# A change to a kernel

A Trainium2 kernel in raw Bass. Each change is traced through the code before it is run; then its result is given, and at the end why.

## The inputs

From the reference program:

~~~python
D_MODEL = 1024
BATCH = 1
SEQ = 512
DEPTH = 1
ROPE_THETA = 10000.0
NORM_EPS = 1e-6
Q_BLOCK = 128
DIFF_HEADS = 4
DIFF_HEAD_DIM = 64
DIFF_V_DIM = 2 * DIFF_HEAD_DIM
DIFF_WIDTH = DIFF_HEADS * DIFF_V_DIM
DIFF_QK_COLS = DIFF_HEADS * 2 * DIFF_HEAD_DIM
MLA_HEADS = 4
MLA_NOPE = 128
MLA_ROPE = 64
MLA_V = 128
MLA_Q_RANK = 384
MLA_KV_RANK = 256
MLA_WIDTH = MLA_HEADS * MLA_V
SPLIT_SIZES = (DIFF_QK_COLS, DIFF_QK_COLS, DIFF_WIDTH, DIFF_WIDTH,
               MLA_Q_RANK, MLA_KV_RANK, MLA_ROPE, MLA_WIDTH,
               D_MODEL, D_MODEL)
IN_COLS = sum(SPLIT_SIZES)
GRID_W = 64
CTX_LEN = 256
N_MIXERS = 2
N_HY_LAYERS = (DEPTH + N_MIXERS - 1) // N_MIXERS
N_ML_LAYERS = DEPTH // N_MIXERS
EPS = 1e-6
SHORT_W = 3
HY_EMB_BANDS = 16
HY_EMB_DIM = 1 + 2 * HY_EMB_BANDS
HY_FILTER_WIDTH = 64
HY_MAX_DECAY = math.log(1e-2) / 0.3
HY_MIN_DECAY = math.log(1e-2) / 1.5
ML_INNER = 2 * D_MODEL
ML_HEADS = 4
ML_HEAD_DIM = ML_INNER // ML_HEADS
ML_QKV_BLOCK = 4
def setup_inputs(seed=0):
    out = dict(first_inputs(seed))
    for name, value in second_inputs(seed + 1).items():
        if name != "x":
            out[name + "_2"] = value
    return out
def setup_inputs(seed=0):
    import zlib
    import numpy as np
    out = dict(_drawn_inputs(seed))
    spreads = {}
    factors = {'diff_lambda_q1': 8.0,
     'diff_lambda_k1': 5.835,
     'diff_lambda_q2': 200.0,
     'diff_lambda_k2': 2.683,
     'diff_subln': 4.235,
     'mla_q_norm': 8.0,
     'mla_kv_norm': 8.0,
     'mod_b_2': 3.383,
     'norm_g_2': 8.0,
     'final_g_2': 19.799,
     'hy_b_in_2': 8.0,
     'hy_sc_b_2': 8.0,
     'hy_f_b1_2': 8.0,
     'hy_f_b2_2': 7.698,
     'hy_f_b3_2': 7.082,
     'hy_freq_2': 8.0,
     'hy_b_out_2': 200.0,
     'ffn_conv_b_2': 59.027}
    for name, (base, spread) in spreads.items():
        noise = np.random.default_rng([zlib.crc32(name.encode()), seed]).standard_normal(out[name].shape)
        drawn = base * np.exp(spread * noise) if base else spread * noise
        out[name] = jnp.asarray(drawn.astype(out[name].dtype))
    for name, factor in factors.items():
        out[name] = (out[name] * factor).astype(out[name].dtype)
    return out
~~~

## The kernel

This version passes the check below. Parts that the changes do not touch are left out, as marked.

~~~python
from contextlib import ExitStack
import math
import numpy as np
import concourse.bass as bass
from concourse import mybir
F32 = mybir.dt.float32
BF16 = mybir.dt.bfloat16
F32R = mybir.dt.float32r
I32 = mybir.dt.int32
ALU = mybir.AluOpType
ACT = mybir.ActivationFunctionType
AX = mybir.AxisListType
P = 128
SEQ, D = 512, 1024
TT = SEQ // P
KD = D // P
NORM_EPS = 1e-6
HEADS = 4
HALF = 32
UNITS = 2 * HEADS
Q_RANK, KV_RANK = 384, 256
KQ, KKV = Q_RANK // P, KV_RANK // P
DIFF_SCALE = 64 ** -0.5
MLA_SCALE = 192 ** -0.5
LAMBDA_INIT = 0.8 - 0.6 * math.exp(0.0)
FFN = 2816
KF = FFN // P
ROWS, COLS = SEQ // 64, 64
TAPS = sorted(((r, c) for r in (-1, 0, 1) for c in (-1, 0, 1)), key=lambda t: t != (0, 0))
BANDS = 16
EMB = 1 + 2 * BANDS
FW = 64
RES = 4
NF = SEQ // RES
CH = 256
K_SPEC = (0, 1, 3, 5)
Z_SPEC = (2, 4, 6, 7)
P_BLOCK = (4, 3, 6, 1)
Q_BLOCK = (5, 0, 7, 2)
SLOT = 4096
RING = 3
MASKED = -1e30
# ... lines 43 to 49 stand in the diff
PI_1 = 6.28125
PI_2 = float(np.float32(np.round((TWO_PI - PI_1) * 2 ** 20) / 2 ** 20))
PI_3 = float(np.float32(TWO_PI - PI_1 - PI_2))
ROUNDER = 1.5 * 2.0 ** 23
PI_BELOW = float(np.nextafter(np.float32(math.pi), np.float32(0)))
SMALL = {}
_at = 0
for _name, _n in (("norm_in", KD), ("norm_g1", KD), ("norm_g2", KD), ("q_norm", KQ), ("kv_norm", KKV),
                  ("hy_b_in", 24), ("hy_sc_w", 72), ("hy_sc_b", 24), ("conv_w", 9 * KF), ("conv_b", KF),
                  ("cond", KD), ("mod_b", 4 * KD), ("minus_t", TT), ("ident", P)):
    SMALL[_name] = slice(_at, _at + _n)
    _at += _n
N_SMALL = _at
EARLY = {}
_at = 0
for _name, _n in (("pos_emb", SEQ), ("f_w1", FW), ("f_w2", FW), ("f_w3", FW), ("f_b", 3), ("freq", 1)):
    EARLY[_name] = slice(_at, _at + _n)
    _at += _n
N_EARLY = _at
ROWED = {}
_at = 0
for _name, _n in (("inv_freq", HALF), ("lam", 4 * 64), ("subln", P)):
    ROWED[_name] = slice(_at, _at + _n)
    _at += _n
N_ROWED = _at
(C_DQ, C_DK, C_DV, C_LAT0, C_LAT1, C_DGATE, C_UQ, C_UKV, C_MGATE, C_GD0, C_GD1, C_GM0, C_GM1,
 C_PD, C_PM, C_WO0, C_WO1, C_FOUT, C_HYZ0) = range(19)
C_HYX0 = C_HYZ0 + 4
C_HYO = C_HYX0 + 2
C_UP = C_HYO + 2
C_DOWN = C_UP + KF // 2
DOWN_K = (8, 8, 6)
N_CHUNKS = C_DOWN + 2 * len(DOWN_K)
BY_TOKENS = (C_DQ, C_DK, C_DV, C_LAT0, C_LAT1, C_DGATE, C_MGATE, C_HYO, C_HYO + 1)
LAT_W = (Q_RANK + KV_RANK + 2 * HALF) // 2
PIECE = SLOT // 4
# ... lines 86 to 89 left out
def build_program(nc, x_d, pos_d, stream_d, mod_d, mod_b_d, small_d, early_d, rowed_d, masks_d,
# ... lines 91 to 97 left out
    with ctx:
# ... lines 99 to 115 left out
        x_sb = sb_twice("x_sb", [P, TT, D])
        hT = sb_twice("hT", [P, KD, SEQ])
        ring = sb_twice("ring", [P, RING, SLOT])
        mod_g = sb("mod_g", [P, 2, D])
        row = sb("row", [P, D])
        small = sb("small", [P, N_SMALL])
        pos_sb = sb("pos_sb", [P, TT], I32)
        masks = sb("masks", [P, 2, P], BF16)
        stat = sb("stat", [P, 96])
        sums = sb("sums", [P, 64])
        mod_part = sb("mod_part", [P, 2 * MOD_POOL_COLS])
        modc = sb("modc", [P, 4 * KD])
        arena = sb_twice("arena", [P, 111 * 256], [(256 * a, 256 * b) for a, b in ((0, 44), (54, 70), (70, 111))])
        bank = [ctx.enter_context(nc.psum_tensor(f"bank{i}", [P, 512], F32))[:, :] for i in range(8)]
        def at(kb, n, tiles=None):
            ap = arena[:, int(kb * 256):int(kb * 256) + n]
            return ap if tiles is None else ap.rearrange("p (a b) -> p a b", a=tiles)
        ident = small[:, SMALL["ident"]]
        def sm(name, i, parts=P):
            c = SMALL[name].start + i
            return small[0:parts, c:c + 1]
        qT = at(0, 2048, HEADS)
        kT = at(8, 2048, HEADS)
        dv = at(16, 2048, TT)
        qn = at(24, 2048, HEADS)
        kn = at(32, 2048, HEADS)
        mv = at(40, 2048, TT)
        qrT = at(48, 1024, 2)
        krT = at(52, 512)
        early = at(54, N_EARLY)
        net = [at(57 + 2 * i, 512) for i in range(4)]
        lat = at(54, TT * 704, TT)
        cqT = at(65, KQ * SEQ, KQ)
        ckvT = at(71, KKV * SEQ, KKV)
        roped = [at(75, 2048, TT), at(83, 2048, TT)]
        kr2 = at(83, TT * P, TT)
# ... lines 152 to 158 stand in the diff
        rowed = at(107, N_ROWED)
        cos_t, sin_t, nsin_t = (at(109 + 0.5 * i, 128) for i in range(3))
        probs1 = [at(54, 1280), at(59, 1280)]
        probs2 = at(64, 1280)
        pT = [at(69, 512), at(71, 512)]
        o_sq = at(73, 512, TT)
        o_tok = [at(107, 512, TT), at(109, 512, TT)]
        sgd = at(91, KD * SEQ, KD)
        sgm = at(32, KD * SEQ, KD)
        junk = at(54, D)
        x_norm = at(16, TT * D, TT)
        norm_row = at(48, D)
        wout = [[hT[0:FW, 2 * d + n, :] for n in range(2)] for d in range(2)]
        abs_sum = [hT[:, 4, :], at(52, 512)]
        deltas = hT[:, 6:8, :].rearrange("p a b -> p (a b)")
        bias_row = at(107, D)[0:1, :]
        norm_half = [at(85, 512)[0:1, :], row[0:1, SEQ:D]]
        decay = [at(62 + 2 * i, 512) for i in range(2)]
        def abs_tap(i, d):
            return at((66 if i < 7 else 54) + 2 * d, 512)
        ones_sq = at(109, P)
        z_buf = [at(52, 512), at(107, 512)]
        x1c, vc = at(48, 512), at(50, 512)
        h3T = row[0:FW, 0:SEQ]
        rope_tmp = row[:, SEQ:D]
        fwd_tab = at(75, 1024, 8)
        inv_tab = at(79, 1024, 8)
        minus_tab = mod_part[:].rearrange("p (a b) -> p a b", a=2)
        spec_y, spec_v, spec_bf, spec_cg = (at(83 + 2 * i, 512) for i in range(4))
        spec_m = [at(54, 512), at(56, 512)]
        spec_t = at(109, 512)
        k_ab = at(58, 4096, 4)
        k_cd = at(91, 4096, 4)
        x0c = at(0, KD * SEQ, KD)
        zT = at(16, 4096, 4)
        hy_mid = sb("hy_mid", [P, 24])
# ... lines 195 to 230 left out
        FIRST_GATE = len(pieces)
# ... lines 232 to 285 left out
        def squares_at(name, i):
            if name in ("x1", "x2"):
                return 13 + 2 * i + (name == "x2")
            return {"n1": 1, "lat": 5, "x3": 21, "x4": 25}[name] + i
# ... lines 290 to 299 left out
        def _(sp):
            for m in range(TT):
                sp.dma_start(x_sb[:, m, :], x_d[m * P:(m + 1) * P, :]).then_inc(sem(f"x_in{m}"), 16)
            def load_chunk(c):
# ... lines 304 to 306 left out
                elif before:
# ... lines 308 to 329 left out
        def _(pe):
# ... lines 331 to 419 left out
            def input_chunk(n, width):
                def held_by(m):
                    i = 4 * n + m
                    return ("rope_out", i + 1) if i < 8 else ("in_out", i - 7)
# ... lines 424 to 430 left out
            def turn_roped(t):
                pe.wait_ge(sem("rope_out"), 4 * t + 4)
# ... lines 433 to 443 left out
            turn(0, [kr2[:, m, :] for m in range(TT)]).then_inc(sem("lat_turned"), 1)
            pe.wait_ge(sem("lat_scaled"), 2)
            for i in range(KQ + KKV):
                take((i + 1) % 4, "lat_out", i + 2)
                turn((i + 1) % 4, [lat[:, m, i * P:(i + 1) * P] for m in range(TT)]).then_inc(sem("lat_turned"), 1)
            pe.wait_ge(sem("lat_out"), 1 + KQ)
            chunk_landed(pe, C_UQ)
            for m in range(TT):
                take(4 + m, "qr_out", m + 1)
# ... lines 453 to 466 left out
            pe.wait_ge(sem("qr_out"), TT)
# ... lines 468 to 500 left out
            def fill(u):
# ... lines 502 to 513 left out
                else:
                    pe.wait_ge(sem("piece_low"), FIRST_GATE + u - 4 + 1)
                    low, high = piece_parts(FIRST_GATE + u - 4)
# ... lines 517 to 519 left out
            def values(u):
                latent, h = u >= HEADS, u % HEADS
                p1 = probs1[u % 2]
                def turn_probs(i):
                    b = 5 + i % 2
                    pe.wait_ge(sem("probs_ready"), 4 * u + i + 1)
                    take(b, "pT_out", 4 * u + i + 1)
                    turn(b, [p1[:, OFF[i] + j * P:OFF[i] + (j + 1) * P] for j in range(i + 1)]).then_inc(sem("p_turned"), 1)
                def weigh(i):
                    pe.wait_ge(sem("pT_out"), 4 * u + i + 1)
# ... lines 530 to 532 left out
                    product(bank[7][:, i * P:(i + 1) * P],
                            [(pT[i % 2][:, j * P:(j + 1) * P], v[:, j, h * P:(h + 1) * P])
                             for j in range(i + 1)]).then_inc(sem("pv_done"), 1)
# ... lines 536 to 549 left out
            for u in range(UNITS):
                if u + 1 < UNITS:
# ... lines 552 to 565 left out
            for i in range(12):
                split_tile(FIRST_GATE + 4 + i, x_low, i % 4, "gate_done", "gate_out", i + 1)
                if i == 1:
                    turn_output(UNITS - 1)
                if i in NET_AFTER:
                    net_layer(NET_AFTER.index(i), 4)
            for i in range(2 * KD):
                o = ((qT, kT), (qn, dv))[i // KD]
                d = i % KD
                if d == 0:
                    pe.wait_ge(sem("oT_low"), (HEADS, UNITS)[i // KD])
# ... lines 577 to 584 left out
            pe.wait_ge(sem("mod_dve_done"), MOD_DVE)
# ... lines 586 to 630 left out
            def table(res):
                return res, (fwd_tab[:, res, :], fwd_tab[:, RES + res, :])
            minus_3 = 3, (minus_tab[:, 0, :], minus_tab[:, 1, :])
            def taps_spectrum(c):
# ... lines 635 to 641 left out
                transform(1, [table(2)], even, odd)
                take(0, "spec_read", i + 1)
                transform(0, [table(0)], even, odd)
                take(2, "spec_copied", 2 * i + 2)
                transform(2, [table(1), table(3)], even, odd)
                take(3, "spec_read", i + 1)
                transform(3, [table(1), minus_3], odd, even)
            def z_spectrum(c):
                pe.wait_ge(sem("zT_out"), 2 * c + 2)
                z = lambda res: zT[:, res, c * CH:(c + 1) * CH]
                for b, res in ((1, 2), (0, 0), (3, 3), (2, 1)):
                    take(b, "spec_read", Z_SPEC[c] + 1)
                    transform(b, [table(res)], z, z)
            def turn_normed(tag, src, k, banks):
# ... lines 656 to 661 left out
                turn(b, [src[:, m, k * P:(k + 1) * P] for m in range(TT)]).then_inc(sem(f"{tag}_turned"), 1)
# ... lines 663 to 772 left out
        def _(act):
            def wait(name, count):
                act.wait_ge(sem(name), count)
            def copy(out, in_):
                return nc.scalar.activation(out, in_, ACT.Copy)
            def split_high(p, past=0):
# ... lines 779 to 781 left out
                elif p >= PIECES and not FIRST_HYZ < p < FIRST_HYZ + PIECES:
# ... lines 783 to 801 left out
            nc.scalar.activation(st(CSILU, KD), small[:, SMALL["cond"]], ACT.Silu).then_inc(sem("cond_ready"), 1)
# ... lines 803 to 807 left out
            for i, t in enumerate((sin_t, cos_t)):
# ... lines 809 to 813 left out
            def input_out(i):
# ... lines 815 to 818 left out
                else:
                    c = LAT_W * (i // 4 - 3)
                    copy(lat[:, m, c:c + LAT_W], in_bank(i)[:, 0:LAT_W]).then_inc(sem("in_out"), 1)
# ... lines 822 to 841 left out
            for m in range(TT):
                square(lat[:, m, 0:Q_RANK], SS_L + m, "lat", 2 * m, cqT[:, 0, :])
                square(lat[:, m, Q_RANK:Q_RANK + KV_RANK], SS_L + 4 + m, "lat", 2 * m + 1, cqT[:, 0, :])
# ... lines 845 to 849 left out
            for i in range(1 + KQ + KKV):
                wait("lat_turned", i + 1)
                b = bank[i % 4]
                if i == 0:
                    ins = copy(krT, b)
                elif i <= KQ:
                    ins = nc.scalar.activation(cqT[:, i - 1, :], b, ACT.Identity, scale=sm("q_norm", i - 1))
                else:
                    ins = nc.scalar.activation(ckvT[:, i - 1 - KQ, :], b, ACT.Identity, scale=sm("kv_norm", i - 1 - KQ))
                ins.then_inc(sem("lat_out"), 1)
            for h in range(HEADS):
                wait("latq_done", TT + h + 1)
                copy(qn[:, h, :], bank[4 + h]).then_inc(sem("qn_out"), 1)
            for i in range(8):
                wait("latk_done", i + 1)
                copy((kn, mv)[i // 4][:, i % 4, :], bank[4 + i % 4]).then_inc(sem("latk_out"), 1)
            for b in range(2):
                wait("qr_turned", b + 1)
                copy(qrT[:, b, :], bank[b]).then_inc(sem("qrT_out"), 1)
            for p in range(FIRST_MGATE, FIRST_GATE):
                split_high(p)
            def exps(u):
                latent = u >= HEADS
                base = 32 * (u % 2)
                for a in range(1 if latent else 2):
                    wait("neg_max", scores_at(u) - (not latent and a == 0))
                    if a == 0 and u >= 2:
                        wait("p_turned", 4 * (u - 1))
                    if a == 1 and u >= 1:
                        wait("probs_ready", 4 * u)
                    for i in range(TT):
                        b, c = score_place(a, i)
                        n = (i + 1) * P
                        p = (probs2 if a else probs1[u % 2])[:, OFF[i]:OFF[i] + n]
                        nc.scalar.activation(p, bank[b][:, c:c + n], ACT.Exp, bias=sums[:, base + 4 * a + i:base + 4 * a + i + 1],
                                             scale=MLA_SCALE if latent else DIFF_SCALE,
# ... lines 886 to 893 stand in the diff
                    n = 4 * u + i
                    wait("p_turned", n + 1)
                    if n >= 2:
                        wait("pv_done", n - 1)
                    copy(pT[i % 2][:, 0:(i + 1) * P], bank[5 + i % 2][:, 0:(i + 1) * P]).then_inc(sem("pT_out"), 1)
            def output_out(u):
                wait("o_turned", u + 1)
                high, whole = (qn, dv) if u >= HEADS else (qT, kT)
                copy(whole[:, u % HEADS, :], bank[6])
                copy(part(high[:, u % HEADS, :]), bank[6]).then_inc(sem("oT_out"), 1)
            exps(0)
            fill_out(0)
            for u in range(UNITS):
                if u + 1 < UNITS:
                    exps(u + 1)
                    fill_out(u + 1)
                probs_out(u)
                if u == 3:
                    wait("fill_out", 4)
                    nc.scalar.activation(mgate, mgate, ACT.Silu).then_inc(sem("mgate_ready"), 1)
                if u:
                    output_out(u - 1)
                if u >= 2:
                    split_high(FIRST_GATE + u - 2)
            act.dma_start(early, early_d).then_inc(sem("early_in"), 16)
            split_high(FIRST_GATE + 6)
            split_high(FIRST_GATE + 7)
            wait("mod_pool_done", MOD_POOL)
            for i in range(12):
                if i - 2 in NET_AFTER:
                    net_out(NET_AFTER.index(i - 2))
                split_high(FIRST_GATE + 8 + i)
                wait("gate_done", i + 1)
                dst = sgd[:, 4 + i, :] if i < 4 else sgm[:, i - 4, :]
                nc.scalar.activation(dst, bank[i % 4], ACT.Sigmoid).then_inc(sem("gate_out"), 1)
                if i == 1:
                    output_out(UNITS - 1)
                if i == 2:
                    nc.scalar.activation(sgd[:, 0:4, :], sgd[:, 0:4, :], ACT.Sigmoid).then_inc(sem("sgd_ready"), 1)
            act.dma_start(norm_row, rows_d[0:1, :].partition_broadcast(P).rearrange("p a d -> p (a d)")).then_inc(sem("norm_row_in"), 16)
            wait("o_ready", UNITS)
            wait("mod_spilled", 16 * MOD_POOL // 2)
            act.dma_start(mod_back, mod_spill_d).then_inc(sem("mod_back_in"), 16)
            act.dma_start(deltas, deltas_d.partition_broadcast(P).rearrange("p a d -> p (a d)")).then_inc(sem("deltas_in"), 16)
            wait("gate_done", 12)
            for m in range(TT):
                act.dma_start(x_sb[:, m, :], x_d[m * P:(m + 1) * P, :]).then_inc(sem(f"x_in{m}"), 16)
            for p in range(FIRST_PD + 4, FIRST_PD + 8):
                split_high(p)
            act.dma_start(mod_part[:], tables_d[:, 2048:2304]).then_inc(sem("tables_in"), 16)
            wait("deltas_in", 16)
            def decay_out(i):
                if i >= 2:
                    wait("taps_scaled", i - 1)
                n, t = i // 4, i % 4
                nc.scalar.activation(decay[i % 2], deltas[:, n * 512:n * 512 + 512], ACT.Exp,
                                     scale=sm("minus_t", t)).then_inc(sem("decay_ready"), 1)
            def abs_out(i):
                n, t = i // 4, i % 4
                if t == 0:
                    wait("taps_fixed", n + 1)
                else:
                    wait("taps_scaled", i + 1)
                if i == 7:
                    wait("squares_done", squares_at("x2", 3))
                elif i:
                    wait("abs_step", i)
                for d in range(2):
                    nc.scalar.activation(abs_tap(i, d), taps(d, n)[:, t, :], ACT.Abs).then_inc(sem("abs_ready"), 1)
            def modg_copy(j):
                wait("modg_done", j + 1)
                copy(mod_g[:, j // 2, (j % 2) * 512:(j % 2) * 512 + 512], bank[2]).then_inc(sem("modg_out"), 1)
            def square_x1(m):
                wait("wo_out", TT + m + 1)
                square(x_sb[:, m, :], SS + m, "x1", m)
            def square_x2(m):
                wait("x2_ready", m + 1)
                act.dma_start(spill_d[m * P:(m + 1) * P, :], x_sb[:, m, :]).then_inc(sem("x_spilled"), 16)
                square(x_sb[:, m, :], SS2 + m, "x2", m)
            decay_out(0)
            decay_out(1)
            for j in range(4):
                modg_copy(j)
                if j < 3:
                    abs_out(j)
                    decay_out(2 + j)
            wait("modc_done", 4)
            act.dma_start(at(75, 2048), tables_d[:, 0:2048]).then_inc(sem("tables_in"), 16)
            act.dma_start(bias_row, rows_d[3:4, :]).then_inc(sem("bias_in"), 16)
            for m in range(TT):
# ... lines 984 to 1104 left out
            up_step(0)
            up_step(1)
            with nc.scalar.Fori(0, 13, 4) as past:
                for t in range(4):
                    up_step(2 + t, past)
            for j in range(18, KF):
                up_step(j)
            hid_high_out(KF - 2)
            silu(KF)
            hid_high_out(KF - 1)
            for p in range(FIRST_DOWN + 4, len(pieces)):
                split_high(p)
            for m in range(TT):
                wait("down_out", 4 + m + 1)
                square(x_sb[:, m, :], SS_L + m, "x4", m, x4_squares)
        @block.gpsimd
        def _(pool):
            steps = [0]
            def wait(name, count):
                pool.wait_ge(sem(name), count)
            def link(ins):
                steps[0] += 1
                ins.then_inc(sem("pool_step"), 1)
                pool.wait_ge(sem("pool_step"), steps[0])
            def rsqrt(dst, src, n, width, name):
                link(nc.gpsimd.tensor_scalar(st(dst, n), st(src, n), 1.0 / width, NORM_EPS, ALU.mult, ALU.add))
                nc.gpsimd.tensor_tensor(st(dst, n), st(dst, n), st(MHALF, n), ALU.pow).then_inc(sem(name), 1)
            link(nc.gpsimd.memset(st(MHALF, 4), -0.5))
            nc.gpsimd.memset(st(ONE), 1.0).then_inc(sem("one_ready"), 1)
            nc.gpsimd.memset(mod_g[:], 0.0).then_inc(sem("mod_g_clear"), 1)
            for m in range(TT):
                wait("squares_done", squares_at("n1", m))
                rsqrt(RS + m, SS + m, 1, D, "roots")
            wait("mod_g_clear", 1)
            pool.dma_start(mod_g[0:1, :, :].rearrange("p a b -> p (a b)"), mod_b_d).then_inc(sem("mod_b_in"), 16)
            C = MOD_POOL_COLS
# ... lines 1141 to 1148 stand in the diff
                wait("squares_done", squares_at("lat", 7))
                rsqrt(RS_L, SS_L, 4, Q_RANK, "roots")
                rsqrt(RS_L + 4, SS_L + 4, 4, KV_RANK, "roots")
            def head_roots(h):
# ... lines 1153 to 1159 stand in the diff
            for j in range(MOD_POOL):
                w = modw_pool[j % 2]
                wait(f"modw_pool_in{j % 2}", 16 * (j // 2 + 1))
                link(nc.gpsimd.tensor_tensor(w, w, cb, ALU.mult))
                for n in (4, 2):
                    link(nc.gpsimd.tensor_tensor(w[:, 0:n, :], w[:, 0:n, :], w[:, n:2 * n, :], ALU.add))
                if j % 2 == 0 and j:
                    wait("mod_spilled", 16 * j // 2)
                nc.gpsimd.tensor_tensor(mod_part[:, j % 2 * C:(j % 2 + 1) * C], w[:, 0, :], w[:, 1, :],
                                        ALU.add).then_inc(sem("mod_pool_done"), 1)
                wait("mod_pool_done", j + 1)
                if j % 2:
                    pool.dma_start(mod_spill_d[:, (j - 1) * C:(j + 1) * C], mod_part[:]).then_inc(sem("mod_spilled"), 16)
                if j + 2 < MOD_POOL:
                    load_pool(j + 2)
                if j == ROOTS_AFTER[0]:
                    latent_roots()
# ... lines 1177 to 1184 stand in the diff
            chunk_landed(pool, C_FOUT)
            fout = chunk(C_FOUT)[0:FW, :]
            for d, op in ((0, ALU.add), (1, ALU.subtract)):
                nc.gpsimd.tensor_tensor(hT[0:FW, 2 * d:2 * d + 2, :].rearrange("p a b -> p (a b)"), fout[:, 0:D],
                                        fout[:, D:2 * D], op).then_inc(sem("wout_ready"), 1)
            def subtract(low, high):
                return nc.gpsimd.tensor_tensor(part(low), low, part(high), ALU.subtract)
            def split_low(p, past=0):
                wait("piece_high", past + (p + 1))
                subtract(*piece_parts(p)).then_inc(sem("piece_low"), 1)
            def hid_low_out(j):
                wait("hid_high", j + 1)
                subtract(hid[:, j, :], hid_high(j)).then_inc(sem("hid_low"), 1)
            def z_product(c):
                wait("hyz_conv", 2 * c + 2)
                if c == 0:
                    wait("norm_done", 2)
                if c == 1:
                    wait("bias_in_taps", 2)
                if c >= 2:
                    wait("z_turned", c - 1)
                nc.gpsimd.tensor_tensor(z_buf[c % 2], x1c, vc, ALU.mult).then_inc(sem("z_ready"), 1)
            def y_low_out(k):
                wait("y_high", k + 1)
                subtract(x0c[:, k, :], y_high(k)).then_inc(sem("y_low"), 1)
            for m in range(TT):
                wait("squares_done", squares_at("x1", m))
                rsqrt(RS + m, SS + m, 1, D, "x_rs")
                wait("squares_done", squares_at("x2", m))
                rsqrt(RS2 + m, SS2 + m, 1, D, "x2_rs")
                if m == 0:
                    split_low(FIRST_HYZ)
                if m < TT - 1:
                    split_low(FIRST_HYZ + m + 1)
            for i in range(16):
                if i and i % 2 == 0:
                    z_product(i // 2 - 1)
                split_low(FIRST_HYZ + PIECES + i)
            z_product(7)
            for i in range(4):
                split_low(FIRST_HYX + PIECES + i)
            for k in range(4):
                split_low(FIRST_HYO + k)
# ... lines 1228 to 1230 left out
            for p in range(FIRST_HYO + PIECES, FIRST_UP + 2):
                split_low(p)
# ... lines 1233 to 1235 left out
            split_low(FIRST_UP + 2)
            split_low(FIRST_UP + 3)
            def up_step(j, past=0):
                split_low(FIRST_UP + 2 * j + 4, 2 * past)
# ... lines 1240 to 1244 left out
                split_low(FIRST_UP + 2 * j + 5, 2 * past)
# ... lines 1246 to 1254 left out
            for p in range(FIRST_DOWN + 4, len(pieces)):
                split_low(p)
# ... lines 1257 to 1260 left out
        def _(dve):
            steps = [0]
            V = nc.vector
            def wait(name, count):
                dve.wait_ge(sem(name), count)
            def link(ins):
                steps[0] += 1
                ins.then_inc(sem("dve_step"), 1)
                dve.wait_ge(sem("dve_step"), steps[0])
            def split_low(p):
                wait("piece_high", p + 1)
                low, high = piece_parts(p)
                V.tensor_tensor(part(low), low, part(high), ALU.subtract).then_inc(sem("piece_low"), 1)
# ... lines 1274 to 1289 left out
            for k in range(KD):
# ... lines 1291 to 1293 left out
                if k % 2:
                    split_low(k // 2)
            wait("input_split", 2 * KD)
            wait("rowed_in", 16)
            wait("pos_in", 16)
            ang = nsin_t
            posf = sums[:, 0:TT]
            link(V.tensor_copy(posf, pos_sb[:]))
            for m in range(TT):
                ins = V.tensor_scalar(ang[:, m * HALF:(m + 1) * HALF], rowed[:, ROWED["inv_freq"]], posf[:, m:m + 1], None, ALU.mult)
            link(ins)
            for i, t in enumerate((sin_t, cos_t)):
                wrap(t, ang, rope_tmp[:, 0:128], i).then_inc(sem("angle_ready"), 1)
            wait("rope_table", 1)
            wait("angle_ready", 2)
            link(V.tensor_scalar(nsin_t, sin_t, -1.0, None, ALU.mult))
            lam = rowed[:, ROWED["lam"]].rearrange("p (a b c) -> p a b c", a=2, b=2)
            prod = rope_tmp[:, 0:128].rearrange("p (a c) -> p a c", a=2)
            link(V.tensor_tensor(prod, lam[:, :, 0, :], lam[:, :, 1, :], ALU.mult))
            V.tensor_reduce(sums[:, 62:64], prod, AX.X, ALU.add).then_inc(sem("lambda_sums"), 1)
            def net_layer(i):
                wait("net_done", i + 1)
                if i:
                    wait("net_out", i)
                fb = early[0:FW, EARLY["f_b"]][:, i:i + 1]
                a, k, r = net[2][0:FW, :], net[3][0:FW, :], net[1][0:FW, :]
                V.tensor_scalar(a, bank[4][0:FW, :], fb, early[0:FW, EARLY["freq"]], ALU.add, ALU.mult).then_inc(sem("net_read"), 1)
                wait("net_read", i + 1)
                wrap(r, a, k, 0).then_inc(sem("net_angle"), 1)
            def mod_chunk(j):
                C = MOD_DVE_COLS
                wait("modw_dve_in", 16 * (j + 1))
                acc = mod_g[:].rearrange("p a b -> p (a b)")[:, j * C:(j + 1) * C]
                w = modw_dve
                for k in range(KD):
                    ins = V.scalar_tensor_tensor(out=acc, in0=w[:, k, :], scalar=st(CSILU + k), in1=acc, op0=ALU.mult, op1=ALU.add)
                    if k < KD - 1:
                        link(ins)
                ins.then_inc(sem("mod_dve_done"), 1)
            def table(t, m, groups, halves):
# ... lines 1334 to 1371 stand in the diff
            for s, (a, n) in enumerate(((0, Q_RANK), (Q_RANK, KV_RANK))):
# ... lines 1373 to 1381 stand in the diff
            for m in range(TT):
                g = dgate[:, m, :].rearrange("p (h c) -> p h c", h=HEADS)
                V.scalar_tensor_tensor(out=g, in0=g, scalar=1.0 - LAMBDA_INIT, in1=sub, op0=ALU.mult,
                                       op1=ALU.mult).then_inc(sem("dgate_ready"), 1)
            for p in range(FIRST_MGATE, FIRST_GATE):
                split_low(p)
            def maxima(u):
                latent = u >= HEADS
                base, maps = 32 * (u % 2), 1 if latent else 2
                wait("scores_done", scores_at(u))
                def maximum(a, i):
                    b, c = score_place(a, i)
                    o = base + 16 + 4 * a + i
                    return V.tensor_reduce(sums[:, o:o + 1], bank[b][:, c:c + (i + 1) * P], AX.X, ALU.max)
                def negate(a):
                    V.tensor_scalar(sums[:, base + 4 * a:base + 4 * a + 4], sums[:, base + 16 + 4 * a:base + 20 + 4 * a],
                                    -(MLA_SCALE if latent else DIFF_SCALE), None, ALU.mult).then_inc(sem("neg_max"), 1)
                for i in range(TT):
                    ins = maximum(0, i)
                if not latent:
                    ins = maximum(1, 1)
                link(ins)
                negate(0)
                if not latent:
                    for i in (0, 2, 3):
                        ins = maximum(1, i)
                    link(ins)
                    negate(1)
            def combine(u):
                base = 32 * (u % 2)
                wait("exp_out", exps_before(u) + 4)
                r1, ratio = sums[:, base + 24:base + 28], sums[:, base + 28:base + 32]
                if u >= HEADS:
                    for i in range(TT):
                        V.reciprocal(r1[:, i:i + 1], sums[:, base + 8 + i:base + 9 + i]).then_inc(sem("probs_ready"), 1)
                    return
                weighted = sums[:, base + 16:base + 20]
                V.reciprocal(r1, sums[:, base + 8:base + 12])
                link(V.tensor_scalar(weighted, sums[:, base + 8:base + 12], st(NLAM), None, ALU.mult))
                wait("exp_out", exps_before(u + 1))
                link(V.reciprocal(ratio, sums[:, base + 12:base + 16]))
                link(V.tensor_tensor(ratio, ratio, weighted, ALU.mult))
                for i in range(TT):
                    s = slice(OFF[i], OFF[i] + (i + 1) * P)
                    V.scalar_tensor_tensor(out=probs1[u % 2][:, s], in0=probs2[:, s], scalar=ratio[:, i:i + 1],
                                           in1=probs1[u % 2][:, s], op0=ALU.mult, op1=ALU.add).then_inc(sem("probs_ready"), 1)
            def output(u):
                base = 32 * (u % 2)
                o = o_tok[u % 2]
                wait("pv_done", 4 * u + 4)
                if u >= 2:
                    wait("o_turned", u - 1)
                r1 = sums[:, base + 24:base + 28].unsqueeze(2).broadcast_to([P, TT, P])
                V.tensor_tensor(o, bank[7].rearrange("p (a b) -> p a b", a=TT), r1, ALU.mult).then_inc(sem("o_read"), 1)
                wait("o_read", u + 1)
                if u < HEADS:
                    link(V.tensor_tensor(o_sq, o, o, ALU.mult))
                    c = SS_H + 4 * (u % 2)
                    V.tensor_reduce(st(c, 4), o_sq, AX.X, ALU.add).then_inc(sem("o_ss"), 1)
            def gate_output(u):
                h, o = u % HEADS, o_tok[u % 2]
                if u < HEADS:
                    wait("roots", TT + 2 + u + 1)
                    r = st(RS_H + 4 * (u % 2), 4).unsqueeze(2).broadcast_to([P, TT, P])
                    link(V.tensor_tensor(o, o, r, ALU.mult))
                    g = dgate
                else:
                    wait("mgate_ready", 1)
                    g = mgate
                V.tensor_tensor(o, o, g[:, :, h * P:(h + 1) * P], ALU.mult).then_inc(sem("o_ready"), 1)
            def split_output(u):
                high, low = ((qn, dv) if u >= HEADS else (qT, kT))
                high, low = high[:, u % HEADS, :], low[:, u % HEADS, :]
                wait("oT_out", u + 1)
# ... lines 1456 to 1462 stand in the diff
                if u:
                    gate_output(u - 1)
                if u + 1 < UNITS:
                    combine(u + 1)
                output(u)
# ... lines 1468 to 1479 stand in the diff
                    net_layer(NET_AFTER.index(p - FIRST_GATE - 8))
            wait("gate_out", 12)
            wait("sgd_ready", 1)
            for d in range(KD):
                wait("merge_done", d + 1)
# ... lines 1485 to 1495 stand in the diff
                wait("modc_read", 1)
                for s, name in enumerate(("norm_g1", "norm_g2")):
                    c = modc[:, (2 * s + 1) * KD:(2 * s + 2) * KD]
                    ins = V.scalar_tensor_tensor(out=c, in0=c, scalar=1.0, in1=small[:, SMALL[name]], op0=ALU.add, op1=ALU.mult)
                ins.then_inc(sem("modc_ready"), 1)
            def add_abs(i):
                n, t = i // 4, i % 4
                a, both = abs_sum[n], abs_tap(i, 0)
                wait("abs_ready", 2 * i + 2)
                ins = V.tensor_tensor(both if t else a, both, abs_tap(i, 1), ALU.max)
                if t:
                    link(ins)
                    ins = V.tensor_tensor(a, a, both, ALU.add)
                ins.then_inc(sem("abs_step"), 1)
                wait("abs_step", i + 1)
            def bias_tap(n):
                s = slice(n * 512, n * 512 + 512)
                wait("norm_done", n + 1)
                V.tensor_copy(norm_half[n], bank[NORM_BANK[n]][0:1, :]).then_inc(sem("norm_read"), 1)
                wait("norm_read", n + 1)
                link(V.tensor_tensor(bias_row[:, s], bias_row[:, s], norm_half[n], ALU.mult))
                wait("taps_scaled", 4 * n + 4)
                tap0 = taps(0, n)[0:1, 0, :]
                V.tensor_tensor(tap0, tap0, bias_row[:, s], ALU.add).then_inc(sem("bias_in_taps"), 1)
            wait("norm_row_in", 16)
            link(V.tensor_tensor(hy_mid[:], small[:, SMALL["hy_b_in"]],
                                 small[:, SMALL["hy_sc_w"].start + 24:SMALL["hy_sc_w"].start + 48], ALU.mult))
            V.tensor_tensor(hy_mid[:], hy_mid[:], small[:, SMALL["hy_sc_b"]], ALU.add).then_inc(sem("mid_ready"), 1)
            def add_wo(i):
                n, m = i // TT, i % TT
                s = slice(n * 512, n * 512 + 512)
                wait(f"x_in{m}", 32)
                wait("wo_done", i + 1)
                V.tensor_tensor(x_sb[:, m, s], x_sb[:, m, s], bank[i % 2], ALU.add).then_inc(sem("wo_out"), 1)
            def scale_taps(i):
                wait("taps_done", i + 1)
# ... lines 1532 to 1589 left out
                ins.then_inc(sem("dve_step"), 1)
                return steps[0]
            def after(n):
                dve.wait_ge(sem("dve_step"), n)
# ... lines 1594 to 1614 left out
            def pointwise(c, beside):
# ... lines 1616 to 1631 left out
                groups = step(V.tensor_tensor(u[:, 1], u[:, 1], bf[:, 0], ALU.add))
# ... lines 1633 to 1636 left out
                after(groups)
# ... lines 1638 to 1762 left out
            def conv_step(j, past=0):
# ... lines 1764 to 1767 left out
                src = bank[2 * j % 8].rearrange("p (r c) -> p r c", c=COLS)
                for t, (dr, dc) in enumerate(TAPS):
# ... lines 1770 to 1773 left out
                    else:
                        dve.wait_ge(sem("tap_added"), 8 * past + (8 * j + t))
                        part_out = out[:, max(0, -dr):ROWS - max(0, dr), max(0, -dc):COLS - max(0, dc)]
                        part_in = src[:, max(0, dr):ROWS + min(0, dr), max(0, dc):COLS + min(0, dc)]
# ... lines 1778 to 1830 left out
def kernel(**inputs):
# ... lines 1832 to 1912 left out
    arrays = {
        "x_in": a["x"][0], "pos_in": np.ascontiguousarray(a["positions"][0].reshape(TT, P).T.astype(np.int32)),
        "weights_in": stream, "mod_w_in": mod, "mod_b_in": a["mod_b_2"][:, by_use[4 * D:]], "small_in": small, "early_in": early,
# ... lines 1916 to 1927 left out
~~~

## The check

Each version is built for the chip and then run in the instruction-level simulator with its race detector on. The run must end, and the outputs must be finite and agree with the reference within bounds. A version can fail by a data race, a semaphore race, a deadlock, NaN or inf, wrong values, a read of memory that it has not written, or a refusal by the build. The simulator fills memory that was never written with NaN and refuses most reads of bytes that still belong to an earlier tile.

## Change 1, to the kernel above

~~~diff
--- before.py
+++ after.py
@@ -43,7 +43,7 @@
 MOD_POOL_COLS = 128
 MOD_POOL = 4 * D // MOD_POOL_COLS
 MOD_DVE_COLS = 256
-LOADS_AFTER = (1, 6, 9, 11, 13, 15, 17)
+MOD_AFTER = (9, 11, 13, 15, 17, 19)
 ROOTS_AFTER = (12, 19, 21, 24, 26)
 MOD_DVE = 2 * D // MOD_DVE_COLS
 TWO_PI = 2.0 * math.pi
@@ -152,7 +152,7 @@
         qr = at(85, 1024, TT)
         dgate = at(75, 2048, TT)
         mgate = at(83, 2048, TT)
-        modw_dve = at(91, 2048, KD)
+        modw_dve = at(65, 2048, KD)
         modw_pool = [at(99, 1024, KD), at(103, 1024, KD)]
         n1_temp = at(75, KD * SEQ, KD)
         mod_back = at(75, 4 * D)
@@ -886,8 +886,6 @@
                                              accum_out=sums[:, base + 8 + 4 * a + i:base + 9 + 4 * a + i]).then_inc(sem("exp_out"), 1)
             def fill_out(u):
                 wait("fill_done", u + 1)
-                if u == 4:
-                    wait("mod_dve_done", MOD_DVE)
                 copy(mgate[:, u, :] if u < 4 else sgd[:, u - 4, :], bank[5]).then_inc(sem("fill_out"), 1)
             def probs_out(u):
                 for i in range(TT):
@@ -1141,8 +1139,9 @@
             def load_pool(j):
                 pool.dma_start(modw_pool[j % 2], mod_d[:, j * 1024:(j + 1) * 1024].rearrange("p (k c) -> p k c", k=KD)).then_inc(sem(f"modw_pool_in{j % 2}"), 16)
             def load_dve(j):
-                if j:
-                    wait("mod_dve_done", j)
+                wait("pT_out", 4 * UNITS) if j == 0 else wait("mod_dve_done", j)
+                if j == 0:
+                    wait("pv_done", 4 * UNITS)
                 a = MOD_POOL * 1024 + j * 2048
                 pool.dma_start(modw_dve, mod_d[:, a:a + 2048].rearrange("p (k c) -> p k c", k=KD)).then_inc(sem("modw_dve_in"), 16)
             def latent_roots():
@@ -1153,7 +1152,6 @@
                 wait("o_ss", h + 1)
                 rsqrt(RS_H + 4 * (h % 2), SS_H + 4 * (h % 2), 4, P, "roots")
             load_pool(0)
-            load_dve(0)
             load_pool(1)
             wait("cond_ready", 1)
             cb = st(CSILU, KD).unsqueeze(2).broadcast_to([P, KD, C])
@@ -1177,8 +1175,8 @@
                 for h in range(HEADS):
                     if j == ROOTS_AFTER[1 + h]:
                         head_roots(h)
-                if j in LOADS_AFTER:
-                    load_dve(LOADS_AFTER.index(j) + 1)
+            for j in range(MOD_DVE):
+                load_dve(j)
             wait("o_turned", UNITS)
             nc.gpsimd.memset(ones_sq, 1.0).then_inc(sem("ones_ready"), 1)
             wait("gate_done", 12)
@@ -1334,38 +1332,37 @@
                 v = t[:, m * HALF:(m + 1) * HALF]
                 return v.unsqueeze(1).broadcast_to([P, groups * halves, HALF])
             def rope_tile(out, src, m, groups):
-                o3 = out.rearrange("p (g c) -> p g c", c=HALF)
-                s3 = src.rearrange("p (g c) -> p g c", c=HALF)
+                o3 = src.rearrange("p (g c) -> p g c", c=HALF)
                 t3 = rope_tmp[:, 0:groups * 64].rearrange("p (g two c) -> p two g c", two=2, c=HALF)
                 s4 = src.rearrange("p (g two c) -> p two g c", two=2, c=HALF)
-                link(V.tensor_tensor(o3, s3, table(cos_t, m, groups, 2), ALU.mult))
-                link(V.tensor_tensor(t3[:, 0], s4[:, 1], table(nsin_t, m, groups, 1), ALU.mult))
+                V.tensor_tensor(t3[:, 0], s4[:, 1], table(nsin_t, m, groups, 1), ALU.mult)
                 link(V.tensor_tensor(t3[:, 1], s4[:, 0], table(sin_t, m, groups, 1), ALU.mult))
-                return V.tensor_tensor(out, out, rope_tmp[:, 0:groups * 64], ALU.add)
+                link(V.tensor_tensor(o3, o3, table(cos_t, m, groups, 2), ALU.mult))
+                return V.tensor_tensor(out, src, rope_tmp[:, 0:groups * 64], ALU.add)
+            def rope_key(out, src, m):
+                t3 = rope_tmp[:, 0:64].rearrange("p (two c) -> p two c", two=2)
+                s3 = src.rearrange("p (two c) -> p two c", two=2)
+                link(V.tensor_tensor(out.rearrange("p (two c) -> p two c", two=2), s3, table(cos_t, m, 1, 2), ALU.mult))
+                link(V.tensor_tensor(t3[:, 0:1], s3[:, 1:2], table(nsin_t, m, 1, 1), ALU.mult))
+                link(V.tensor_tensor(t3[:, 1:2], s3[:, 0:1], table(sin_t, m, 1, 1), ALU.mult))
+                return V.tensor_tensor(out, out, rope_tmp[:, 0:64], ALU.add)
             wait("rope_table", 2)
             for p in range(4, 8):
                 split_low(p)
-            wait("mod_b_in", 16)
-            wait("cond_ready", 1)
-            mod_chunk(0)
             for i in range(8):
                 wait("in_done", in_done_at(i))
+                wait("rope_out", i) if i else wait("lambda_sums", 1)
                 rope_tile(roped[i // 4][:, i % 4, :], in_bank(i), i % 4, 8).then_inc(sem("rope_out"), 1)
                 split_low(8 + i)
-                if i % 4 == 3:
-                    mod_chunk(1 + i // 4)
-            for p in range(16, 20):
+            for p in range(16, 24):
                 split_low(p)
-            mod_chunk(3)
-            for p in range(20, 24):
-                split_low(p)
-            mod_chunk(4)
+            wait("rope_out", 8)
             wait("lambda_exps", 1)
             link(V.tensor_scalar(st(NLAM), sums[:, 61:62], sums[:, 60:61], LAMBDA_INIT, ALU.subtract, ALU.subtract))
             wait("in_out", 12)
             wait("qk_turned", 8)
             for m in range(TT):
-                link(rope_tile(kr2[:, m, 0:64], lat[:, m, 640:704], m, 1))
+                link(rope_key(kr2[:, m, 0:64], lat[:, m, 640:704], m))
                 ins = V.tensor_copy(kr2[:, m, 64:128], kr2[:, m, 0:64])
             ins.then_inc(sem("kr_ready"), 1)
             wait("roots", TT + 2)
@@ -1373,9 +1370,10 @@
                 for m in range(TT):
                     ins = V.tensor_scalar(lat[:, m, a:a + n], lat[:, m, a:a + n], st(RS_L + 4 * s + m), None, ALU.mult)
                 ins.then_inc(sem("lat_scaled"), 1)
-            mod_chunk(5)
             for m in range(TT):
                 wait("latq_done", m + 1)
+                if m:
+                    wait("qr_out", m)
                 rope_tile(qr[:, m, :], bank[4 + m][:, 0:256], m, 4).then_inc(sem("qr_out"), 1)
             wait("dgate_out", TT)
             sub = rowed[:, ROWED["subln"]].unsqueeze(1).broadcast_to([P, HEADS, P])
@@ -1456,7 +1454,6 @@
                 V.tensor_tensor(part(low), low, part(high), ALU.subtract).then_inc(sem("oT_low"), 1)
             maxima(0)
             combine(0)
-            mod_chunk(6)
             for u in range(UNITS):
                 if u + 1 < UNITS:
                     maxima(u + 1)
@@ -1468,12 +1465,14 @@
                 if u >= 2:
                     split_output(u - 2)
                     split_low(FIRST_GATE + u - 2)
-                elif u == 1:
-                    mod_chunk(7)
             gate_output(UNITS - 1)
             split_output(UNITS - 2)
+            wait("mod_b_in", 16)
+            wait("cond_ready", 1)
             for p in range(FIRST_GATE + 6, FIRST_PD + 4):
                 split_low(p)
+                if p - FIRST_GATE in MOD_AFTER:
+                    mod_chunk(MOD_AFTER.index(p - FIRST_GATE))
                 if p == FIRST_GATE + 8:
                     split_output(UNITS - 1)
                 if p - FIRST_GATE - 8 in NET_AFTER:
@@ -1485,11 +1484,14 @@
                 V.tensor_tensor(sgd[:, d, :], sgd[:, d, :], bank[d], ALU.mult).then_inc(sem("merge_out"), 1)
                 if d % 2:
                     split_low(FIRST_PD + 4 + d // 2)
+            mod_chunk(6)
             for d in range(KD):
                 wait("merge_done", KD + d + 1)
                 wait("merge_out", KD + d)
                 link(V.tensor_tensor(sgm[:, d, :], sgm[:, d, :], bank[d], ALU.mult))
                 V.tensor_tensor(sgd[:, d, :], sgd[:, d, :], sgm[:, d, :], ALU.add).then_inc(sem("merge_out"), 1)
+                if d == 3:
+                    mod_chunk(7)
             def modulation():
                 wait("modc_done", 4)
                 V.tensor_tensor(modc[:], bank[3][:, 0:4 * KD], small[:, SMALL["mod_b"]], ALU.add).then_inc(sem("modc_read"), 1)
~~~

### Trace

1. Hunks in order.
   - `LOADS_AFTER` becomes `MOD_AFTER = (9, 11, 13, 15, 17, 19)`.
   - `modw_dve` moves from `at(91, 2048, KD)` to `at(65, 2048, KD)`.
   - `fill_out` loses its wait on `mod_dve_done`.
   - `load_dve(0)` gains waits on `pT_out` and `pv_done`. All eight loads move behind the `MOD_POOL` loop.
   - `rope_tile` now works in place on `src`. `rope_key` is new, and waits on `rope_out`, `lambda_sums` and `qr_out` are added.
   - The `mod_chunk` calls move from the early vector code to the gate loop (0 to 5), between the merge loops (6), and after `d == 3` of the second merge (7).

2. Arena arithmetic. `at(kb, n)` starts at element `256*kb`, so one unit is 1 KiB of fp32. The new `modw_dve` covers elements 16640 to 18688, KiB 65 to 73. Printed aliases there are `cqT` (65–71), `ckvT` (71–75), `probs2` (64–69), `pT` (69–73), `decay[1]` (64–66) and `abs_tap` for i < 7 (66–70). `net[3]` is 63–65, `lat` is 54–65 and `o_sq` is 73–75; all three lie outside. Each alias needs an order on both sides.

3. Start of the new lifetime: can `load_dve(0)` land on `probs2` or `pT` in use? It waits for `pT_out` 32 and `pv_done` 32. The last `pT` write is n = 31, which makes `pT_out` 32. The last matmul reading `pT` makes `pv_done` 32. `probs2` is last read in `combine(3)`, before `probs_ready` 16, which the later turns need. `cqT` and `ckvT` feed the latent products ahead of attention. The start closes.

4. The old place: does dropping the `fill_out` wait expose `sgd`? At u = 4 the scalar engine writes `sgd[:, 0, :]`, KiB 91–93, formerly `modw_dve`. The new buffer is not there. `modw_pool` holds 99–107, which is `sgd[:, 4..7]`. Those are written after `wait("mod_pool_done", MOD_POOL)`. Closed.

5. Counts. The gate loop runs p − FIRST_GATE from 6 to 19: four gate chunks of four pieces, then four `C_PD` pieces. `MOD_AFTER` hits 9, 11, 13, 15, 17 and 19, giving chunks 0 to 5; then come 6 and 7. Eight chunks of 256 columns cover the 2048 of `mod_g`. `mod_chunk(j)` waits for `16*(j+1)`, and `load_dve(j)` waits for `mod_dve_done` j. Loads therefore alternate with chunks, and one semaphore never has two loads in flight. `mod_b_in` and `cond_ready` are waited for before chunk 0.

6. Can this hang? GpSimd reaches `load_dve(0)` after its `MOD_POOL` loop, which needs DMAs and `o_ss` up to 4. Both come before the vector engine's gate loop. `pv_done` 32 and `pT_out` 32 come from `values(7)` and `probs_out(7)`, which need `probs_ready`, already given by `combine(7)`. The scalar engine waits for `mod_pool_done`, which does not depend on `load_dve`. GpSimd's following waits, `o_turned`, `gate_done` and `C_FOUT`, are after chunk 6. No printed cycle appears.

7. In-place rope. For i = 0 the first two products read `in_bank(0)` and write both halves of `rope_tmp`. `link` on the second covers both as the vector queue is strict FIFO. The cosine product then overwrites the fp32 bank, linked, and the add reads bank plus `rope_tmp`. The Trainium skill on PSUM allows a VectorE instruction one PSUM tensor input and 4-byte writes; each instruction here has one PSUM input and one SBUF input. Next trip, `wait("rope_out", i)` orders the last `rope_tmp` read before it is rewritten. At i = 0, `lambda_sums` guards `prod`. At i = 7, `rope_out` 7 is waited for, and `rope_out` 8 precedes `rope_key`. For `qr`, `qr_out` m plays the same part. The bank release counts are unchanged. Closed.

8. `rope_key` shapes: `s3` is [P,2,32], `s3[:, 1:2]` is [P,1,32], and `table(nsin_t, m, 1, 1)` is [P,1,32]. The products are linked, and the whole call is linked before the copy into columns 64–128. Legal and ordered.

9. End of the new lifetime: what orders `decay[1]`, elements 16384 to 16896, after chunks 6 and 7? The overlap is 16640–16896, exactly `w[:, 0, :]`. The writer is `decay_out(1)` on the scalar engine. Its only internal wait is `if i >= 2: wait("taps_scaled", i - 1)`, so i = 1 waits for nothing itself. Ahead of it stand `o_ready`, `mod_spilled`, `gate_done` 12, `split_high(FIRST_PD+4..+7)`, a table DMA issue and `wait("deltas_in", 16)`. The one printed scalar wait on `mod_dve_done` was the removed `fill_out` one.

10. Could hidden waits in `split_high` supply the order? The vector engine runs `split_low(FIRST_PD + 4 + d // 2)` at d = 7 of the first merge, waiting for `piece_high` of piece FIRST_PD+7. That precedes `mod_chunk(6)` in its stream. So the scalar engine's last `split_high` must finish before chunk 6 starts, and no wait inside it can depend on chunk 6 or 7. What remains is a DMA issue and `deltas_in`, whose DMA was issued earlier still in the scalar stream. `decay_out(0)` and `decay_out(1)` are then free to run while the vector engine performs chunk 6, or merges d = 0..3 and chunk 7.

11. Concrete overlap: after `piece_high` FIRST_PD+8, the vector engine subtracts, then reads `w[:, 0, :]` of chunk 6. The scalar engine writes `decay[1]` over those bytes. `load_dve(7)` also waits only for `mod_dve_done` 7 and writes them by DMA. Nothing orders either pair with `decay_out(1)`. The tensor engine's `mod_dve_done` wait comes after its merge loop and does not gate the first two decays. As the Trainium skill's overview says, engines run independently and synchronise only through semaphores.

12. Weighing: steps 3 to 8 close. The unordered write of step 9 exists on every schedule, since the order is absent by construction; damaged decay or modulation values would be its consequence. `abs_tap` starts only after `taps_fixed` and adds nothing earlier. The forecast is a data race on KiB 65–66 between `decay[1]` and `modw_dve`.

Verdict before the run: it fails with a data race (chance of passing: 4 in 100).

### Result

The version failed with a data race.

~~~text
RaceCondition: Single-core race (core 0)
WRITE(arena) without proper synchronization with prior op READ(arena) which is DVE instruction #381, but this WRITE is only synchronized with DVE instructions through #380.
Prior Instruction I-7367 : DVE TensorScalarPtr wait:S[modw_dve_in]>=96 out=[dt.float32@mod_g_set+1280:[[2048, 128], [1, 256]]] in=[dt.float32@arena_set+16640:[[28416, 128], [1, 256]], dt.float32@stat_set+70:[[96, 128], [1, 1]], dt.float32@mod_g_set+1280:[[2048, 128], [1, 256]]] op0=AluOpType.mult reverse0=False op1=AluOpType.add reverse1=False apply_transpose=False is_tensor_scalar_addr=False is_scalar_tensor_tensor=True is_tensor_tensor_scan=False negate_second_output=False  update:S[dve_step]++1
Current Instruction I-5258 : ACT Activation out=[dt.float32@arena_set+16384:[[28416, 128], [1, 512]]] in=[dt.float32@hT_set+3072:[[4096, 128], [1, 512]], 0, dt.float32@small_set+410:[[541, 128], [1, 1]], 0] func=ActivationFunctionType.Exp  update:S[decay_ready]++1
  Fi
~~~

## Trying a fix

Step 9 found this fault. The ACT Exp write at arena 16384, 512 wide, is `decay_out(1)`. The DVE read at 16640, with `modw_dve_in` 96 and `mod_g` column 1280, is k = 0 of `mod_chunk(5)`, one chunk earlier than that step named. The message is cut after "Fi".

~~~diff
--- before.py
+++ after.py
@@ -970,4 +970,5 @@
                 square(x_sb[:, m, :], SS2 + m, "x2", m)
             decay_out(0)
+            wait("mod_dve_done", MOD_DVE)
             decay_out(1)
             for j in range(4):
~~~

`mod_dve_done` 8 follows every read of `modw_dve`, and chunk 7 itself waits for the last load, so both hazards on `decay[1]` close; `decay[0]` ends at KiB 64. The risk is a deadlock: chunk 7 needs merges whose scalar splits are already done, and likely nothing later from the scalar engine. The count reaches exactly 8. A second hidden overlap in a left-out line remains possible. Chance of passing: 88 in 100.

The patched version passed the check.

The run confirms that one scalar wait for all eight chunks closes the race and that the build and run end, so the deadlock risk did not come true in the simulator; the patched version was not run on a chip. The patch cures the fault. It gives up only the freedom of `decay_out(1)` to overlap the late chunks; `decay_out(0)` stays free. The forecast's "likely nothing later" was a guess at left-out lines.

## Why change 1 failed

The deciding rule is the Trainium skill's: engines run in parallel and order only through semaphores, so the next writer of a buffer's bytes must be ordered after their last reader, by its own wait or through a chain of waits. In the original kernel the weights lay at KiB 91 to 99, apart from `decay`, and the `fill_out` wait on `mod_dve_done` guarded `sgd` there. A chip would be exposed to corrupted weights or decay (not run).

The trace in hindsight. The forecast was right, and by the right cause: steps 9 and 11 hold. Step 9 asks only about order "after chunks 6 and 7", and step 11 makes the overlap concrete with chunk 6; the reported read is already in chunk 5, issued after `split_low` of FIRST_GATE + 19. Chunks 6 and 7 were unordered as well, and the patched version's wait covers all three.

Step 2's list under "Printed aliases there are" lacks `k_ab`, `at(58, 4096, 4)`, KiB 58–74. Step 10 reasons about `split_high` bodies partly left out; the message's limit of #380 shows that they gave no sufficient order. Step 6's doubt about a hang is settled for the simulator by the patched version, which keeps those waits.

To carry over. When a buffer moves to a new arena place or its use moves later, list every alias of its range and check that each next writer is ordered after the last use, by a wait on its own engine or by a chain of waits that reaches it.
